# A change to a kernel

A Trainium2 kernel in raw Bass. Each change is traced through the code before it is run; then its result is given, and at the end why.

## The inputs

From the reference program:

~~~python
D_MODEL = 1024
BATCH = 1
SEQ = 256
DEPTH = 2
N_EVEN = (DEPTH + 1) // 2
N_ODD = DEPTH // 2
EPS = 1e-6
GM_GROUPS = 4
GM_CH = D_MODEL // 8
GM_WIDTH = GM_GROUPS * GM_CH
GM_CHUNK = 128
POOL_WINDOWS = (2, 4, 8, 16)
POOL_GROUPS = len(POOL_WINDOWS)
POOL_CH = D_MODEL // 8
POOL_WIDTH = POOL_GROUPS * POOL_CH
POOL_MAXW = max(POOL_WINDOWS)
EVEN_IN = 2 * GM_WIDTH + POOL_WIDTH
EVEN_MIX = GM_WIDTH + POOL_WIDTH
DA_HEADS = D_MODEL // 128
DA_QK_DIM = 64
DA_V_DIM = 2 * DA_QK_DIM
DA_Q_WIDTH = DA_HEADS * 2 * DA_QK_DIM
DA_V_WIDTH = DA_HEADS * DA_V_DIM
ODD_IN = 2 * DA_Q_WIDTH + DA_V_WIDTH
Q_BLOCK = 128
ROPE_THETA = 10000.0
PEER_HEADS = 8
PEER_NKEYS = 128
PEER_EXPERTS = PEER_NKEYS * PEER_NKEYS
PEER_QDIM = 256
PEER_HALF = PEER_QDIM // 2
PEER_TOPK = 16
PEER_TOKEN_BLOCK = 128
DEPTH_2 = 1
N_MEM = 256
D_MIX = D_MODEL
HEAD_DIM = 64
RET_WIDTH = D_MIX // 2
RWKV_WIDTH = D_MIX - RET_WIDTH
RET_HEADS = RET_WIDTH // HEAD_DIM
RWKV_HEADS = RWKV_WIDTH // HEAD_DIM
def setup_inputs(seed=0):
    out = dict(first_inputs(seed))
    for name, value in second_inputs(seed + 1).items():
        if name != "x":
            out[name + "_2"] = value
    return out
def setup_inputs(seed=0):
    import zlib
    import numpy as np
    out = dict(_drawn_inputs(seed))
    spreads = {}
    factors = {'norm_mix': 3.981,
     'norm_ffn': 3.41,
     'ev_g_v': 8.0,
     'ev_b_s': 7.454,
     'ev_pool_scale': 6.049,
     'od_lam_q1': 8.0,
     'od_g_sub': 7.06,
     'ret_gn_w_2': 2.876,
     'ret_gn_b_2': 7.042,
     'rwkv_w_up_2': 8.0,
     'rwkv_a0_2': 3.865,
     'rwkv_a_up_2': 3.745,
     'rwkv_k_k_2': 3.352,
     'rwkv_k_a_2': 2.755,
     'rwkv_gn_w_2': 3.26,
     'rwkv_gn_b_2': 7.379,
     'norm_xattn_2': 8.0,
     'norm_mem_2': 7.089,
     'norm_mlp_2': 5.928}
    for name, (base, spread) in spreads.items():
        noise = np.random.default_rng([zlib.crc32(name.encode()), seed]).standard_normal(out[name].shape)
        drawn = base * np.exp(spread * noise) if base else spread * noise
        out[name] = __import__('jax').numpy.asarray(drawn.astype(out[name].dtype))
    for name, factor in factors.items():
        out[name] = (out[name] * factor).astype(out[name].dtype)
    return out
~~~

## The kernel

This version passes the check below. Parts that the changes do not touch are left out, as marked.

~~~python
import math
import numpy as np
import concourse.bass as bass
from concourse import mybir
F32 = mybir.dt.float32
F32R = mybir.dt.float32r
I32 = mybir.dt.int32
U32 = mybir.dt.uint32
ALU = mybir.AluOpType
ACT = mybir.ActivationFunctionType
AX_X = mybir.AxisListType.X
P = 128
D = 1024
KB = D // P
T = 256
TT = T // P
BANK = 512
RING = 4
HEADS, TOPK, KEYS = 8, 16, 128
CHUNK = 64
# ... lines 21 to 29 left out
def shape_constants():
# ... lines 31 to 39 left out
    half = (p % 32).astype(np.float32)
# ... lines 41 to 50 left out
    at = 0
# ... lines 52 to 61 left out
    attn_mask = np.concatenate([diag, np.zeros((P, P), np.float32), diag], axis=1)
    decay = np.zeros((P, 8, 3 * P), np.float64)
    j = p[:, None]
    for h in range(8):
        lg = np.log(1.0 - 2.0 ** (-5.0 - h))
        i0 = np.arange(T)[None, :]
# ... lines 68 to 80 stand in the diff
    return {
        "resident": resident, "even_mask": even_mask, "inv_count": inv_count.reshape(P, -1),
        "attn_mask": attn_mask, "decay": decay.reshape(P, -1).astype(np.float32),
        "rwkv_masks": rwkv_masks, "reset": reset,
# ... lines 85 to 87 left out
        self.sem = nc.alloc_semaphore(name)
        self.base = 0
    def at(self, n):
        return n + self.base
    def close(self, raised):
        self.base += raised
class Chain:
    def __init__(self, signal, engine):
        self.steps, self.engine, self.n = signal, engine, 0
# ... lines 97 to 102 left out
        self.tiles, self.count, self.first = tiles, count, first
def view(t, at, n, w):
    return t[:, at:at + n * w].rearrange("p (n w) -> p n w", w=w)
# ... lines 106 to 108 left out
        self.at = sb("pick_at", [P, TT, 2, TOPK], U32)
        self.at_f = sb("pick_at_f", [P, TT, 2, TOPK])
        self.sums = sums
# ... lines 112 to 125 left out
class Core:
    def __init__(self, nc, dram):
# ... lines 128 to 138 left out
        self.scratch = over("scratch", [P, 2 * KB * T], F32, h_at)
# ... lines 140 to 151 left out
        self.work = sb("work", [P, 512])
        self.squares = sb("squares", [P, 2, T])
        self.kept = sb("kept", [P, 16 * T])
        self.kv = view(self.kept, 0, 16, T)
        self.later = view(self.kept, 0, 2, D)
# ... lines 157 to 162 stand in the diff
        self.mod = sb("mod", [P, 2, 48])
        self.gain = sb("gain", [P, 4, KB])
        self.trig = sb("trig", [P, 4, T])
        self.pick = Picks(sb, self.kept[:, 3 * D + RING * P:4 * D].rearrange("p (t a b) -> p t a b", t=TT, a=TOPK))
        self.banks = nc.alloc_psum_tensor("bank", [P, 8 * BANK], F32)
        self.bank = [self.banks[:, i * BANK:(i + 1) * BANK] for i in range(8)]
# ... lines 169 to 171 left out
    def sig(self, name):
        if name not in self.flags:
            self.flags[name] = Signal(self.nc, name)
        return self.flags[name]
    def c(self, name):
        a, b = CONST[name]
        return self.const[:, a:b]
# ... lines 179 to 181 left out
    def keep_warm(self, count, bank=7):
        for _ in range(count):
            self.nc.tensor.matmul(self.bank[bank][:], self.c("zeros"), self.const[:, 0:BANK], start=True, stop=True)
    def add_segment(self, name):
        tiles = self.dram[name]
        first = self.segments[-1].first + self.segments[-1].count if self.segments else 0
# ... lines 188 to 254 left out
        sums = self.bank[4][:, 0:T]
# ... lines 256 to 266 left out
        return self.nc.scalar.activation(root, root, ACT.Exp, scale=-0.5)
# ... lines 268 to 284 left out
    def product(self, out, slot, rhs, k, start, stop):
        high, low = self.high[:, slot, k * P:(k + 1) * P], self.low[:, slot, k * P:(k + 1) * P]
        skip = not (start or stop)
        mm = None
# ... lines 289 to 295 stand in the diff
        multiplied, rounded, lowered = sig("norm_scaled"), sig("norm_rounded"), sig("norm_lowered")
        seg, k = self.take_segment()
        following = self.segments[k + 1] if (squares is not None or aside_act is not None) and k + 1 < len(self.segments) else None
        blocks = seg.count // groups
        per_turn = RING * groups
        scaled = view(self.arena, 0, KB, T)
        with nc.Block() as block:
            @block.sync
            def _(sp):
                for dst, name in loads:
                    sp.dma_start(dst, self.dram[name]).then_inc(loaded.sem, 16)
# ... lines 307 to 372 left out
            def _(act):
# ... lines 374 to 379 left out
                if halves is not None:
                    self.make_high(act, seg, 0, 0)
                    for n in range(KB // 2):
                        if first is not None:
                            act.wait_ge(multiplied.sem, multiplied.at(n + 1))
                        nc.scalar.activation(pair(self.h_high, n), pair(halves, n), ACT.Identity).then_inc(rounded.sem, 1)
                    self.make_high(act, seg, 0, 1)
                    self.make_high(act, seg, 0, 2)
                if norm is not None:
                    shift = norm[2]
                    for c in range(KB):
                        act.wait_ge(multiplied.sem, multiplied.at(c + 1))
# ... lines 392 to 397 stand in the diff
                    if done:
# ... lines 399 to 403 left out
                    elif following:
                        self.make_high(act, following, 0, n + RING - 1 - seg.count)
# ... lines 406 to 411 stand in the diff
            def _(dve):
                finish, make = take_out(dve) if engine == "vector" else nothing, make_low(dve)
# ... lines 414 to 416 left out
                if halves is not None:
                    if first is not None:
                        first(0).then_inc(multiplied.sem, 1)
                    self.make_low(dve, seg, 0, 0)
                    for n in range(KB // 2):
                        if first is not None and n + 1 < KB // 2:
                            first(n + 1).then_inc(multiplied.sem, 1)
# ... lines 424 to 428 left out
                if norm is not None:
                    src, gain, shift, by = norm
# ... lines 431 to 470 left out
    def copy_to(self, dst, func=ACT.Identity, offset=0):
        return lambda n, bank: self.nc.scalar.activation(dst[:, n + offset, :], bank, func)
    def add_to_x(self, gate=None):
        def fn(n, bank):
            x = self.x[:, n, :]
            if gate is None:
                return self.nc.vector.tensor_tensor(x, bank, x, ALU.add)
            return self.nc.vector.scalar_tensor_tensor(out=x, in0=bank, scalar=gate(n), in1=x, op0=ALU.mult, op1=ALU.add)
        return fn
    def load(self, eng, pairs):
        loaded = self.sig("small_loaded")
        for dst, name in pairs:
            eng.dma_start(dst, self.dram[name]).then_inc(loaded.sem, 16)
        eng.wait_ge(loaded.sem, loaded.at(16 * len(pairs)))
        return 16 * len(pairs)
# ... lines 486 to 492 stand in the diff
    if n < EARLY_MODS:
        n = (n - FIRST_MODS) % 16
        return core.arena[:, (16 + n) * D:(17 + n) * D]
    return core.later[:, n % 2, :]
def load_modulations(core, sp, q):
    first = FIRST_MODS + 4 * q
    buffer = core.arena[:, (16 + 4 * (q % 4)) * D:(20 + 4 * (q % 4)) * D].rearrange("p (n c) -> p n c", n=4)
    tiles = core.dram["ada_first"][first:first + 4].rearrange("n p c -> p n c")
    sp.dma_start(buffer, tiles).then_inc(core.sig(f"mod_chunk{q}_loaded").sem, 16)
def modulations(core, dve, blocks):
    nc, sig = core.nc, core.sig
    step, weighed = sig("mod_step"), sig("mod_weighed")
    link = Chain(step, dve)
    mod = core.mod[:].rearrange("p l n -> p (l n)")
    def biased(first, last):
        part = mod[:, first:last]
        link(nc.vector.tensor_tensor(part, part, core.col("ada_b")[:, first:last], ALU.add))
    def gain(layer, which, name):
        scale = core.mod[:, layer, (3 * which + 1) * KB:(3 * which + 2) * KB]
        link(nc.vector.scalar_tensor_tensor(out=core.gain[:, 2 * layer + which, :], in0=scale, scalar=1.0,
                                            in1=core.col(f"{name}{layer}"), op0=ALU.add, op1=ALU.mult))
    for n in blocks:
        if n < FIRST_MODS:
            dve.wait_ge(sig(f"mod{n}_loaded").sem, 16)
        elif n < EARLY_MODS:
            dve.wait_ge(sig(f"mod_chunk{(n - FIRST_MODS) // 4}_loaded").sem, 16)
        else:
            dve.wait_ge(sig(f"mod_slot{n % 2}_loaded").sem, 16 * ((n - EARLY_MODS) // 2 + 1))
        block = modulation_block(core, n)
        i = nc.vector.scalar_tensor_tensor(out=block, in0=block, scalar=1.0, in1=core.silu[:], op0=ALU.mult, op1=ALU.mult,
# ... lines 523 to 528 stand in the diff
            biased(0, 2 * KB)
            gain(0, 0, "norm_mix")
        elif n == 3 * KB - 1:
            biased(2 * KB, 3 * KB)
# ... lines 533 to 541 stand in the diff
def load_later_modulation(core, eng, n):
    if n >= 2 * MODS:
        return
    i = n - EARLY_MODS
    if i >= 2:
        eng.wait_ge(core.sig("mod_weighed").sem, i - 1)
# ... lines 548 to 554 stand in the diff
        eng.dma_start(table[c], zeros).then_inc(cleared.sem, 16)
class MemoryProjection:
    def __init__(self, core):
        self.core = core
        self.seg, k = core.take_segment()
        self.following = core.segments[k + 1]
        self.used, self.kept = core.sig("tiles_used"), core.sig("memory_kept")
# ... lines 562 to 580 left out
        core = self.core
# ... lines 582 to 591 left out
        core = self.core
# ... lines 593 to 595 left out
def setup(core):
    nc, sig = core.nc, core.sig
    row_loaded, cols_loaded, tables = sig("row_loaded"), sig("cols_loaded"), sig("tables_loaded")
    silu_kept = sig("silu_kept")
    with nc.Block() as block:
# ... lines 601 to 614 left out
        def _(act):
# ... lines 616 to 624 left out
            for k in range(KB):
                core.square_apart(act, view(core.scratch, 0, KB, T), core.x, k)
            core.take_root(act, core.work[:, 0:T])
# ... lines 628 to 634 stand in the diff
            core.sum_parts(pe, view(core.scratch, 0, KB, T))
            core.keep_warm(12)
        @block.vector
        def _(dve):
            nc.vector.memset(core.scratch[:, 9 * T:9 * T + 1], 0.0).then_inc(sig("bank_free").sem, RING)
            nc.vector.memset(core.scratch[:, 10 * T:10 * T + 1], 0.0).then_inc(sig("tiles_used").sem, RING)
# ... lines 641 to 647 left out
def angle_parts(core):
    A = core.arena
# ... lines 650 to 656 left out
    for which, freq in enumerate(("inv_freq_a", "inv_freq_b")):
# ... lines 658 to 682 left out
        mm = core.nc.tensor.transpose(dst_banks[n // 4][:, (n % 4) * P:(n % 4 + 1) * P], block, core.c("ident"))
        if n % 4 == 3 or n == len(src) - 1:
            mm.then_inc(raised.sem, 1)
def token_major(core, jobs, aside=None):
    nc, sig = core.nc, core.sig
    turned, kept = sig("turned"), sig("turned_kept")
    groups = []
    for src, dst in jobs:
        blocks = src.shape[1]
# ... lines 692 to 714 left out
    nc, sig, A = core.nc, core.sig, core.arena
    proj = view(A, 2048, 12, T)
# ... lines 717 to 719 left out
    centred, squares, tokens = view(A, 5120, 4, T), view(A, 6144, 4, T), view(A, 7168, 2, 4 * P)
# ... lines 721 to 723 left out
    mask, cat = A[:, 13952:14080], view(A, 14336, 8, T)
# ... lines 725 to 728 left out
    wide = [P, 4, T]
    root = core.work[:, 0:T]
# ... lines 731 to 786 left out
    token_major(core, [(centred, tokens)], aside=lambda dve: modulations(core, dve, range(30, 34)))
# ... lines 788 to 820 left out
def mixer_norm(core, layer):
    return core.x, core.gain[:, 2 * layer, :], core.mod[:, layer, 0:KB], core.work[:, 0:T]
# ... lines 823 to 827 left out
    nc, sig, A = core.nc, core.sig, core.arena
    queries, keys = view(A, 0, 16, T), view(A, 4096, 16, KEYS)
    loads = [(A[:, 4096:4096 + 16 * KEYS], f"peer_keys{layer}")]
# ... lines 831 to 836 left out
    scored, kept = sig("keys_scored"), sig("key_scores_kept")
# ... lines 838 to 871 left out
    sums = lambda n: b.sums[:, n].rearrange("p a b -> p (a b)")
# ... lines 873 to 947 left out
def load_gates(core, sp, layer, n):
    slot = n % RING
    if n >= RING:
        weighed = core.sig("acts_weighed")
# ... lines 952 to 959 left out
def peer_scores(core, layer):
    nc, sig = core.nc, core.sig
    used, free, step, picked = sig("tiles_used"), sig("bank_free"), sig("dve_step"), sig("experts_picked")
    exped, gated, turned, cleared = sig("gates_exped"), sig("gates_ready"), sig("turned"), sig("table_cleared")
# ... lines 964 to 971 left out
    with nc.Block() as block:
# ... lines 973 to 979 stand in the diff
        @block.tensor
# ... lines 981 to 993 left out
        def _(act):
            for n in range(P):
                act.wait_ge(used.sem, seg.first + RING + n + 1)
# ... lines 997 to 1002 left out
                if ahead in exp_at:
# ... lines 1004 to 1011 stand in the diff
            scatter_gates(core, pool, layer, range(SCATTERED_EARLY))
        @block.vector
# ... lines 1014 to 1024 stand in the diff
                    total = b.total[:, 0:1] if h < HEADS else b.total[:, HEADS:2 * HEADS]
# ... lines 1026 to 1046 left out
def peer_weigh(core, layer):
    nc, sig, b = core.nc, core.sig, core.pick
# ... lines 1049 to 1052 left out
    groups, ring, size = P // 4, 4, [P, 4, P]
    scattered, gated, cleared = sig("gates_scattered"), sig("gates_ready"), sig("table_cleared")
# ... lines 1055 to 1141 left out
def peer_output(core, layer):
    nc, sig = core.nc, core.sig
    used, summed, rounded, split = sig("tiles_used"), sig("experts_summed"), sig("act_rounded"), sig("act_split")
    early, late, turned = sig("early_tokens_kept"), sig("late_tokens_kept"), sig("turned")
    kept = sig("x_kept")
    seg, k = core.take_segment()
    following = core.segments[k + 1]
    beside = layer == 0
# ... lines 1150 to 1152 left out
    halves = [slice(h * BANK, (h + 1) * BANK) for h in range(2)]
    squares = view(core.arena, 4096, KB, T)
    weighed = sig("acts_weighed")
    mem_loaded, mem_squared, mem_added, mem_summed, mem_logged = (
        sig(n) for n in ("mem_loaded", "mem_squared", "mem_added", "mem_summed", "mem_logged"))
    mem_total = core.work[:, T:2 * T]
    with nc.Block() as block:
# ... lines 1160 to 1206 left out
        def _(act):
            ahead = RING - 1
            for n in range(P):
                if n >= ahead:
                    act.wait_ge(used.sem, seg.first + RING + n - ahead + 1)
# ... lines 1212 to 1219 stand in the diff
                    if m >= 2:
# ... lines 1221 to 1223 left out
            if not beside:
                act.wait_ge(mem_summed.sem, 1)
                nc.scalar.activation(mem_total, core.bank[0][:, 0:T], ACT.Ln, bias=core.c("eps"), scale=1.0 / D).then_inc(mem_logged.sem, 1)
                act.wait_ge(mem_logged.sem, 1)
                nc.scalar.activation(mem_total, mem_total, ACT.Exp, scale=-0.5).then_inc(mem_logged.sem, 1)
            for h in range(2):
                act.wait_ge(summed.sem, summed.at(h + 1))
                nc.scalar.activation(tokens[:, 0, halves[h]], out[h][:], ACT.Identity).then_inc(early.sem, 1)
            core.make_high(act, following, 0, 0)
            core.make_high(act, following, 0, 1)
            for d in range(KB):
                core.square_apart(act, squares, core.x, d, kept)
            core.make_high(act, following, 0, 2)
# ... lines 1237 to 1243 stand in the diff
                slot = n % RING
# ... lines 1245 to 1288 left out
def rope(core, src, dst, pairs, cos, sin, clearing=False, memory=None):
    nc, sig = core.nc, core.sig
    swapped, taken, straight = sig("halves_swapped"), sig("halves_taken"), sig("straight_ready")
    step = sig("dve_step")
    two = [P, 2, T]
    cosb, sinb = (a.unsqueeze(1).to_broadcast(two) for a in (cos, sin))
    side = core.scratch[:, 0:4 * BANK].rearrange("p (b n t) -> p b n t", b=4, n=2)
    with nc.Block() as block:
# ... lines 1297 to 1318 left out
                clear_table(core, act, 1)
# ... lines 1320 to 1326 stand in the diff
        @block.vector
# ... lines 1328 to 1341 left out
def block_rms(core, src, blocks, ones, count, eps, squares, root, centre=None, memory=None, tiles=(), highs=(), lows=()):
    nc, sig = core.nc, core.sig
# ... lines 1344 to 1399 left out
def odd_mixer(core):
    nc, sig, A = core.nc, core.sig, core.arena
    proj, turned, tokens, o = view(A, 0, 24, T), view(A, 6144, 16, T), view(A, 10240, 2, 8 * P), view(A, 12288, 8, T)
    squares, root = view(A, 14336, 8, T), view(A, 16384, 8, T)
    mask = A[:, 18432:18432 + 384]
    probs = A[:, 18816:18816 + 2 * 768].rearrange("p (b m k) -> p b m k", b=2, m=2)
    combined, combined_T = view(A, 20352, 2, 384), view(A, 21120, 2, 384)
# ... lines 1407 to 1413 stand in the diff
    with nc.Block() as block:
# ... lines 1415 to 1418 left out
        def _(dve):
# ... lines 1420 to 1423 left out
            nc.vector.tensor_scalar(gain, core.col("od_g_sub"), 1.0 - LAM_INIT, None, ALU.mult).then_inc(sig("lam_summed").sem, 1)
# ... lines 1425 to 1435 left out
    scored, peaked, exped, weighed, flipped, kept, mixed = (sig(x) for x in (
        "heads_scored", "heads_peaked", "heads_exped", "heads_weighed", "heads_flipped", "flips_kept", "heads_mixed"))
    scored_taken, mixed_taken = sig("scores_taken"), sig("mixed_taken")
    of = lambda a, h, m, i: a[:, 4 * (h % 2) + 2 * i + m:4 * (h % 2) + 2 * i + m + 1]
    sums = lambda h, m, i: of(total, h, m, i)
    minus_peak = lambda h, m, i: of(peak, h, m, i)
    span = (slice(0, P), slice(P, 3 * P))
    with nc.Block() as block:
# ... lines 1444 to 1465 left out
                    mm = nc.tensor.transpose(flips[:, at * P:(at + 1) * P], w[:, c * P:(c + 1) * P], core.c("ident"))
# ... lines 1467 to 1514 left out
        def _(act):
            for h in range(HEADS + 1):
# ... lines 1517 to 1527 left out
                if h < HEADS:
                    act.wait_ge(flipped.sem, flipped.at(h + 1))
                    src, dst = core.bank[4 + h % 2], combined_T[:, h % 2]
                    nc.scalar.activation(dst, src[:, 0:384], ACT.Identity).then_inc(kept.sem, 1)
    step.close(step.used)
    for s in (scored, peaked, exped, weighed, flipped, kept, mixed, scored_taken, mixed_taken):
        s.close(HEADS)
    block_rms(core, o, 8, "ones", P, core.c("eps"), squares, root)
# ... lines 1536 to 1542 stand in the diff
    with nc.Block() as block:
        @block.vector
        def _(dve):
            for k in range(KB):
                nc.vector.scalar_tensor_tensor(out=core.x[:, k, :], in0=core.x[:, k, :], scalar=core.col(gain, k), in1=root,
                                               op0=ALU.mult, op1=ALU.mult).then_inc(kept.sem, 1)
# ... lines 1549 to 1561 left out
def second_projection(core):
    nc, sig = core.nc, core.sig
    multiplied, rounded = sig("mem_scaled"), sig("mem_rounded")
    scaled, gain, root = view(core.arena, 14592, KB, T), core.col("norm_mem_2"), core.work[:, T:2 * T]
# ... lines 1566 to 1581 left out
    core.linear("scalar", core.copy_to(view(core.arena, 0, 32, T)), norm=plain_norm(core, "norm_mix_2"), aside=on_vector,
                aside_act=on_scalar)
# ... lines 1584 to 1589 left out
def retention(core, memory):
    nc, sig, A = core.nc, core.sig, core.arena
    proj, turned, tokens = view(A, 0, 31, T), view(A, 10496, 8, T), view(A, 12544, 2, 4 * P)
# ... lines 1593 to 1597 left out
    differ, scaled, shift = sig("shift_differences"), sig("shifts_scaled"), view(A, 22784, 15, T)
    on_pool = range(8, 15)
    mu = lambda b: core.col("rwkv_mu_2", b) if b < 14 else core.col("rwkv_mu_tail")[0:32]
# ... lines 1601 to 1607 stand in the diff
        def _(sp):
            n[0] = core.load(sp, [(A[:, 13568:13568 + 8 * 384], "decay")] + later)
            memory.load(sp, 1, 2)
        @block.gpsimd
        def _(pool):
# ... lines 1613 to 1615 left out
            i.then_inc(scaled.sem, 1)
            pool.wait_ge(scaled.sem, scaled.at(1))
# ... lines 1618 to 1620 left out
        def _(pe):
            for h in range(8):
                half = slice(64 * (h % 2), 64 * (h % 2) + 64)
# ... lines 1624 to 1630 left out
            for h in range(8):
                half = slice(64 * (h % 2), 64 * (h % 2) + 64)
# ... lines 1633 to 1668 left out
    centred, squares, root = view(A, 13568, 4, T), view(A, 14592, 4, T), view(A, 15616, 4, T)
# ... lines 1670 to 1694 left out
def rwkv(core, memory):
    nc, sig, A = core.nc, core.sig, core.arena
    proj, cat = view(A, 0, 31, T), view(A, 20736, 8, T)
    step = sig("dve_step")
    spots = [8192 + 1024 * i for i in range(12)] + [22784 + 1024 * i for i in range(4)] + [1024 * i for i in range(4)] + [30976]
# ... lines 1700 to 1704 left out
    sig_w, a, gate, kk, squares, norm = area(0), area(2), area(3), area(4), area(5), area(6)
    hidden, sums = sig("hidden_ready"), sig("low_rank_ready")
# ... lines 1707 to 1800 left out
    upto, before, inverse, rest = area(7), area(8), area(9), area(10)
    a_in, b_out, k_out, r_in, b_end, k_end = area(5), area(6), area(9), area(7), area(11), area(12)
# ... lines 1803 to 1805 left out
    with nc.Block() as block:
# ... lines 1807 to 1833 left out
        def _(act):
            act.wait_ge(exped.sem, exped.at(1))
            for dst, src, scale in ((upto, decay_sum, 1.0), (before, before, 1.0), (inverse, decay_sum, -1.0), (rest, rest, 1.0)):
                nc.scalar.activation(dst, src, ACT.Exp, scale=scale).then_inc(exped.sem, 1)
# ... lines 1838 to 1843 left out
    bonus_terms = logs
# ... lines 1845 to 1854 stand in the diff
    Q_c = Q.rearrange("p n (c k) -> p n c k", c=CHUNKS)
    eye2 = core.c("eye2")
    full, out_ready = sig("products_ready"), sig("products_kept")
    def tile(t):
# ... lines 1859 to 1961 stand in the diff
                dve.wait_ge(full.sem, full.at(1))
                nc.vector.tensor_copy(LV, core.bank[0][:].rearrange("p (h k) -> p h k", h=8)).then_inc(out_ready.sem, 1)
                for g in range(2):
                    dve.wait_ge(full.sem, full.at(2 + g))
                    nc.vector.tensor_copy(both[:, 4 * g:4 * g + 4, :], bank4(1 + g)).then_inc(out_ready.sem, 1)
                for c in range(2):
                    dve.wait_ge(full.sem, full.at(4 + c))
                    chunk = 2 * t + c
                    for b in range(4):
                        nc.vector.scalar_tensor_tensor(out=M_T_c[:, b, chunk, :], in0=eye2,
                                                       scalar=core.work[:, b * CHUNKS + chunk:b * CHUNKS + chunk + 1],
                                                       in1=core.bank[3 + c][:, b * 64:(b + 1) * 64], op0=ALU.mult, op1=ALU.add)
                    nc.vector.tensor_copy(Q_c[:, :, chunk, :], core.bank[3 + c][:, T:2 * T].rearrange("p (n k) -> p n k", n=4))
                dve.wait_ge(full.sem, full.at(6))
                nc.vector.tensor_tensor(R2[:, :, tk], r_in[:, :, tk], bank4(5), ALU.add)
                nc.vector.tensor_copy(y[:, :, tk], bank4(6))
        full.close(6)
        out_ready.close(3)
    for t in range(TT):
        tile(t)
    states = view(A, spots[8], 12, 64)
    state = lambda c: states[:, 4 * (c - 1):4 * c, :]
    part = lambda h: slice(64 * (h % 2), 64 * (h % 2) + 64)
    with nc.Block() as block:
        @block.tensor
        def _(pe):
            for c in range(1, CHUNKS):
                pe.wait_ge(out_ready.sem, out_ready.at(c))
# ... lines 1990 to 2014 left out
    centred, squares, root = area(0), area(1), area(2)
# ... lines 2016 to 2053 left out
    nc, sig, A = core.nc, core.sig, core.arena
# ... lines 2055 to 2061 left out
    scored, peaked, exped, weighed, flipped, kept, mixed, mixed_taken = (sig(x) for x in (
        "heads_scored", "heads_peaked", "heads_exped", "heads_weighed", "heads_flipped", "flips_kept", "heads_mixed", "mixed_taken"))
# ... lines 2064 to 2172 left out
        at = COLS_AT[0]
# ... lines 2174 to 2178 left out
    for layer in range(2):
# ... lines 2180 to 2199 left out
    for layer in range(2):
# ... lines 2201 to 2211 left out
    out["od_lam"] = np.ascontiguousarray(np.tile(np.stack(
        [i[f"od_lam_{n}"].reshape(64) for n in ("q1", "k1", "q2", "k2")])[None], (P, 1, 1)))
# ... lines 2214 to 2241 left out
    stored, scaled = core.sig("stored"), core.sig("norm_scaled")
    gain, root = core.col("norm_final_2"), core.work[:, 0:T]
# ... lines 2244 to 2255 left out
def program(nc, dram, out, steps=STEPS, source=None):
    core = Core(nc, dram)
    for name in SEGMENTS:
        core.add_segment(name)
    for _, step in steps:
# ... lines 2261 to 2279 left out
~~~

## The check

Each version is built for the chip and then run in the instruction-level simulator with its race detector on. The run must end, and the outputs must be finite and agree with the reference within bounds. A version can fail by a data race, a semaphore race, a deadlock, NaN or inf, wrong values, a read of memory that it has not written, or a refusal by the build. The simulator fills memory that was never written with NaN and refuses most reads of bytes that still belong to an earlier tile.

## Change 1, to the kernel above

~~~diff
--- before.py
+++ after.py
@@ -68,13 +68,12 @@
         decay[:, h, 0:T] = np.where(i0 >= j, np.exp(lg * np.maximum(i0 - j, 0)), 0.0) / 8.0
         i1 = np.arange(P)[None, :]
         decay[:, h, T:] = np.where(i1 >= j, np.exp(lg * np.maximum(i1 - j, 0)), 0.0) / 8.0
+    row, column = p[:, None] % CHUNK, np.arange(CHUNK)[None, :]
     levels = []
     for lv in range(6):
         b = 2 ** lv
-        levels.append((t // (2 * b) == s // (2 * b)) & (s // b == t // b + 1) & (s // CHUNK == t // CHUNK))
-    chunk_same = s // CHUNK == t // CHUNK
-    before = (s < t) & chunk_same
-    upto = (s <= t) & chunk_same
+        levels.append((column // (2 * b) == row // (2 * b)) & (row // b == column // b + 1))
+    before, upto = row < column, row <= column
     rwkv_masks = np.concatenate([np.concatenate(levels, 1), before, upto], 1).astype(np.float32)
     reset = np.ones((P, 4 * T), np.float32)
     reset[:, ::CHUNK] = 0.0
@@ -157,6 +156,7 @@
         self.mem = view(self.kept, 0, KB, T)
         self.silu = self.kept[:, 2 * D:3 * D]
         self.gates = view(self.kept, 3 * D, RING, P)
+        self.zeros = self.kept[:, 3 * D:4 * D]
         self.table = [nc.dram_tensor(f"gate_table{layer}", (P * P * P, 1), F32, kind="Internal").ap() for layer in range(2)]
         self.const = sb("const", [P, dram["resident"].shape[1]])
         self.cols = sb("cols", [P, dram["cols"].shape[1]])
@@ -289,7 +289,7 @@
         for i, (w, x) in enumerate(((high, rhs[0]), (high, rhs[1]), (low, rhs[0]))):
             mm = self.nc.tensor.matmul(out, w, x, start=(start and i == 0), stop=(stop and i == 2), skip_group_check=skip)
         return mm
-    def linear(self, engine, take, groups=1, rhs=None, loads=(), aside=None, per_tile=1, norm=None, squares=None, root=None, aside_act=None, halves=None, first=None):
+    def linear(self, engine, take, groups=1, rhs=None, loads=(), aside=None, per_tile=1, norm=None, squares=None, root=None, aside_act=None, issue=None, halves=None, first=None):
         nc, sig = self.nc, self.sig
         free, used, loaded = sig("bank_free"), sig("tiles_used"), sig("small_loaded")
         rhs_high, rhs_low = rhs or (self.h_high, self.h_low)
@@ -392,6 +392,7 @@
                         bias = 0.0 if shift is None else shift[:, c:c + 1]
                         nc.scalar.activation(self.h_high[:, c, :], scaled[:, c, :], ACT.Identity, bias=bias).then_inc(rounded.sem, 1)
                 steps = iter(()) if aside_act is None else aside_act(act)
+                issued = iter(()) if issue is None else issue(act)
                 for n in range(seg.count):
                     last = n + 1 == seg.count
                     done = (n + 1) % groups == 0
@@ -406,6 +407,7 @@
                     if squares is not None and done and not last:
                         self.square(act, squares, n // groups, free if squares is self.x else None)
                     next(steps, None)
+                    next(issued, None)
                 if squares is not None:
                     self.take_root(act, root)
             @block.vector
@@ -486,7 +488,10 @@
 MODS = 6 * KB
 FIRST_MODS = 2 * KB
 EARLY_MODS = 5 * KB
-LATER = 2 * MODS - EARLY_MODS
+IN_KEYS, IN_VALUES, IN_ODD = 12, 28, 12
+MIXED_BY = EARLY_MODS + IN_KEYS + IN_VALUES
+ODD_BY = MIXED_BY + IN_ODD
+KEYS_FROM = P - 2 * IN_KEYS
 def modulation_block(core, n):
     if n < FIRST_MODS:
         return core.arena[:, n * D:(n + 1) * D]
@@ -523,6 +528,9 @@
                                            accum_out=mod[:, n:n + 1])
         if n + 1 in (2 * KB, 3 * KB, 5 * KB, 2 * MODS):
             link(i)
+        elif n + 1 == MIXED_BY:
+            i.then_inc(weighed.sem, 1)
+            dve.wait_ge(weighed.sem, n + 1 - EARLY_MODS)
         elif n >= EARLY_MODS:
             i.then_inc(weighed.sem, 1)
         if n == 2 * KB - 1:
@@ -533,9 +541,11 @@
         elif n == 5 * KB - 1:
             biased(3 * KB, 5 * KB)
             gain(0, 1, "norm_ffn")
+        elif n == MIXED_BY - 1:
+            biased(EARLY_MODS, MIXED_BY)
+            gain(1, 0, "norm_mix")
         elif n == 2 * MODS - 1:
-            biased(EARLY_MODS, 2 * MODS)
-            gain(1, 0, "norm_mix")
+            biased(MIXED_BY, 2 * MODS)
             gain(1, 1, "norm_ffn")
         yield
     step.close(link.n)
@@ -548,7 +558,7 @@
     eng.dma_start(modulation_block(core, n), core.dram["ada_later"][i]).then_inc(core.sig(f"mod_slot{n % 2}_loaded").sem, 16)
 CLEARINGS = 4
 def clear_table(core, eng, layer):
-    cleared, zeros = core.sig("table_cleared"), core.later[:, 0, :].unsqueeze(1).to_broadcast([P, P * P // D // CLEARINGS, D])
+    cleared, zeros = core.sig("table_cleared"), core.zeros.unsqueeze(1).to_broadcast([P, P * P // D // CLEARINGS, D])
     table = core.table[layer].rearrange("(p c n w) o -> c p n (w o)", p=P, c=CLEARINGS, w=D)
     eng.wait_ge(core.sig("zeros_made").sem, layer + 1)
     for c in range(CLEARINGS):
@@ -628,7 +638,7 @@
             core.first_parts(act, "high")
         @block.gpsimd
         def _(pool):
-            nc.gpsimd.memset(core.later[:, 0, :], 0.0).then_inc(sig("zeros_made").sem, 1)
+            nc.gpsimd.memset(core.zeros, 0.0).then_inc(sig("zeros_made").sem, 1)
         @block.tensor
         def _(pe):
             pe.wait_ge(tables.sem, 16)
@@ -973,7 +983,6 @@
         @block.sync
         def _(sp):
             if layer == 0:
-                sp.wait_ge(cleared.sem, 16 * CLEARINGS)
                 for n in range(EARLY_MODS, EARLY_MODS + 2):
                     load_later_modulation(core, sp, n)
             core.stream(sp, seg, k)
@@ -1004,8 +1013,8 @@
                     h = exp_at[ahead]
                     act.wait_ge(picked.sem, picked.at(h + 1))
                     nc.scalar.activation(gates(h), gates(h), ACT.Exp).then_inc(exped.sem, 1)
-                if layer == 0 and n % RING == RING - 1 and 3 <= n // RING < LATER // 2 + 3:
-                    load_later_modulation(core, act, EARLY_MODS + n // RING - 1)
+                if layer == 0 and n >= KEYS_FROM and n % 2 == 0:
+                    load_later_modulation(core, act, EARLY_MODS + 2 + (n - KEYS_FROM) // 2)
         @block.gpsimd
         def _(pool):
             pool.wait_ge(cleared.sem, 16 * CLEARINGS * (layer + 1))
@@ -1014,11 +1023,12 @@
         def _(dve):
             link = Chain(step, dve)
             picking = (i for t in range(TT) for h in range(HEADS) for i in pick_experts(core, link, scores, t, h))
-            steps = modulations(core, dve, range(EARLY_MODS, EARLY_MODS + LATER // 2))
+            steps = modulations(core, dve, range(EARLY_MODS, EARLY_MODS + IN_KEYS))
             done, all_steps = 0, TT * HEADS * PICK_STEPS
+            dve.wait_ge(cleared.sem, 16 * CLEARINGS * (layer + 1))
             for n in range(RING - 1, P):
                 core.make_low(dve, seg, n - n % RING, n % RING)
-                if layer == 0 and n >= 10 and n % RING == 2:
+                if layer == 0 and n >= KEYS_FROM and n % 2 == 0:
                     next(steps, None)
                 if n in gate_at:
                     h = gate_at[n]
@@ -1212,8 +1222,8 @@
                     core.make_high(act, seg, n - n % RING, n % RING)
                 act.wait_ge(weighed.sem, weighed.at(n + 1))
                 nc.scalar.activation(core.act_high[:, n % RING, :], acts[:, n, :], ACT.Identity).then_inc(rounded.sem, 1)
-                if beside and n >= 12 and n % 4 == 0:
-                    load_later_modulation(core, act, EARLY_MODS + LATER // 2 + n // 4 - 1)
+                if beside and n >= 12 and n % 4 == 0 and n // 4 - 1 < IN_VALUES + 2:
+                    load_later_modulation(core, act, EARLY_MODS + IN_KEYS + n // 4 - 1)
                 if not beside and n >= 40 and n % 8 == 0 and n // 8 - 5 < KB:
                     m = n // 8 - 5
                     act.wait_ge(mem_loaded.sem, 16)
@@ -1237,7 +1247,7 @@
             core.take_root(act, core.work[:, 0:T])
         @block.vector
         def _(dve):
-            steps = modulations(core, dve, range(EARLY_MODS + LATER // 2, 2 * MODS))
+            steps = modulations(core, dve, range(EARLY_MODS + IN_KEYS, MIXED_BY))
             for n in range(P):
                 if n + 1 < P and n + 1 >= WEIGHED_EARLY:
                     weigh(core, dve, acts, n + 1)
@@ -1320,7 +1330,7 @@
         @block.gpsimd
         def _(pool):
             if clearing:
-                nc.gpsimd.memset(core.later[:, 0, :], 0.0).then_inc(sig("zeros_made").sem, 1)
+                nc.gpsimd.memset(core.zeros, 0.0).then_inc(sig("zeros_made").sem, 1)
             for n in range(pairs):
                 nc.gpsimd.tensor_tensor(dst[:, 2 * n:2 * n + 2, :], src[:, 2 * n:2 * n + 2, :], cosb, ALU.mult) \
                     .then_inc(straight.sem, 1)
@@ -1407,7 +1417,18 @@
     lam = A[:, 21888:21888 + 256].rearrange("p (n d) -> p n d", n=4)
     peak, total, minus_lam = A[:, 22144:22152], A[:, 22152:22160], A[:, 22160:22164]
     product, gain = A[:, 22164:22164 + 64], A[:, 22228:22229]
-    core.linear("scalar", core.copy_to(proj), loads=[(mask, "attn_mask"), (lam, "od_lam")], norm=mixer_norm(core, 1))
+    def every_second(dve, blocks):
+        for _ in modulations(core, dve, blocks):
+            yield
+            yield
+    def loads(act, blocks):
+        for n in blocks:
+            yield
+            load_later_modulation(core, act, n)
+            yield
+    core.linear("scalar", core.copy_to(proj), loads=[(mask, "attn_mask"), (lam, "od_lam")], norm=mixer_norm(core, 1),
+                aside=lambda dve: every_second(dve, range(MIXED_BY, ODD_BY)),
+                issue=lambda act: loads(act, range(MIXED_BY + 2, ODD_BY + 2)))
     rope(core, proj[:, 0:16], turned, 8, core.trig[:, 1, :], core.trig[:, 0, :], clearing=True)
     token_major(core, [(proj[:, 16:24], tokens)])
     step, act_step = sig("dve_step"), sig("lam_exped")
@@ -1536,7 +1557,9 @@
     def scaled(n):
         part = o[:, 2 * n:2 * n + 2, :]
         return nc.vector.scalar_tensor_tensor(out=part, in0=part, scalar=gain, in1=root[:, 2 * n:2 * n + 2, :], op0=ALU.mult, op1=ALU.mult)
-    core.linear("vector", halves=o, first=scaled, take=core.add_to_x(lambda n: core.mod[:, 1, n + 2 * KB:n + 2 * KB + 1]), squares=core.x, root=core.work[:, 0:T])
+    core.linear("vector", halves=o, first=scaled, take=core.add_to_x(lambda n: core.mod[:, 1, n + 2 * KB:n + 2 * KB + 1]), squares=core.x, root=core.work[:, 0:T],
+                aside=lambda dve: every_second(dve, range(ODD_BY, 2 * MODS)),
+                issue=lambda act: loads(act, range(ODD_BY + 2, 2 * MODS)))
 def norm_in_place(core, gain):
     nc, kept = core.nc, core.sig("x_kept")
     root, squares = core.work[:, 0:T], view(core.arena, 4096, KB, T)
@@ -1601,7 +1624,7 @@
     rows = lambda x, b: x[0:P if b < 14 else 32, b, :]
     p = proj[:, 16:31]
     later = [(A[:, 31744:31744 + 512], "rwkv_up"), (A[:, 32256:32768], "rwkv_g_up"), (core.scratch[0:32, 3584:4096], "rwkv_g_up_tail"),
-             (core.scratch[:, 2048:2048 + 8 * P], "rwkv_masks")]
+             (core.scratch[:, 2048:2048 + 8 * CHUNK], "rwkv_masks")]
     n = [0]
     with nc.Block() as block:
         @block.sync
@@ -1845,10 +1868,11 @@
     a_tok, b_tok, k_tok, v_tok = (view(A, spots[i], 2, 4 * P) for i in (0, 1, 2, 14))
     token_major(core, [(a_in, a_tok), (b_end, b_tok), (k_end, k_tok), (v, v_tok)], aside=lambda dve: memory.lows(dve, 12, 13, 14))
     wide = lambda at: view(A, at, 8, P)
-    masks = view(core.scratch, 2048, 8, P)
-    NT, inv, inv_T = wide(spots[8]), wide(spots[10]), wide(spots[11])
-    M1, LT = wide(spots[12]), wide(spots[15])
-    RB, RK = wide(spots[16]), wide(spots[17])
+    narrow = lambda at: view(A, at, 8, CHUNK)
+    masks = view(core.scratch, 2048, 8, CHUNK)
+    NT, inv, inv_T = narrow(spots[8]), narrow(spots[10]), narrow(spots[11])
+    M1, LT = narrow(spots[12]), narrow(spots[15])
+    RB, RK = narrow(spots[16]), narrow(spots[17])
     LV, both = view(core.scratch, 0, 8, 64), wide(spots[18])
     M_T, Q, R2, y = area(19), area(4), area(20), view(core.scratch, 1024, 4, T)
     M_T_c = M_T.rearrange("p n (c k) -> p n c k", c=CHUNKS)
@@ -1859,103 +1883,109 @@
         tk = slice(t * P, (t + 1) * P)
         half = lambda h: slice(64 * (h % 2), 64 * (h % 2) + 64)
         hc = lambda h: slice(h * 64, (h + 1) * 64)
-        mask = lambda i: masks[:, i, :].unsqueeze(1).to_broadcast([P, 4, P])
+        rows = lambda c: slice(CHUNK * c, CHUNK * (c + 1))
+        of_chunk = lambda c: slice(t * P + CHUNK * c, t * P + CHUNK * (c + 1))
+        mask = lambda i, heads=4: masks[:, i, :].unsqueeze(1).to_broadcast([P, heads, CHUNK])
         kinds = [(b_out, a_in, NT, 6), (k_out, a_in, LT, 6), (b_out, r_in, RB, 7), (k_out, r_in, RK, 7)]
         bank4 = lambda i: core.bank[i][:].rearrange("p (h k) -> p h k", h=4)
+        half4 = lambda i: core.bank[i][:, 0:4 * CHUNK].rearrange("p (h k) -> p h k", h=4)
         with nc.Block() as block:
             @block.tensor
             def _(pe):
                 for n, (left, right, _, _) in enumerate(kinds):
-                    for g in range(2):
-                        for h in range(g, 8, 2):
-                            mm = nc.tensor.matmul(core.bank[2 * n + g][:, (h // 2) * P:(h // 2 + 1) * P], left[half(h), h // 2, tk],
-                                                  right[half(h), h // 2, tk], start=True, stop=True)
-                        mm.then_inc(full.sem, 1)
+                    for h in range(8):
+                        for c in range(2):
+                            mm = nc.tensor.matmul(core.bank[n][rows(c), hc(h)], left[half(h), h // 2, of_chunk(c)],
+                                                  right[half(h), h // 2, of_chunk(c)], start=True, stop=True, skip_group_check=True)
+                    mm.then_inc(full.sem, 1)
             @block.vector
             def _(dve):
                 for n, (_, _, dst, which) in enumerate(kinds):
-                    for g in range(2):
-                        dve.wait_ge(full.sem, full.at(2 * n + g + 1))
-                        nc.vector.tensor_tensor(dst[:, g:8:2, :], bank4(2 * n + g), mask(which), ALU.mult)
+                    dve.wait_ge(full.sem, full.at(n + 1))
+                    nc.vector.tensor_tensor(dst, core.bank[n][:].rearrange("p (h k) -> p h k", h=8), mask(which, 8), ALU.mult)
             @block.gpsimd
             def _(pool):
                 for g in range(8):
-                    nc.gpsimd.tensor_copy(inv[:, g, :], core.c("ident"))
-                    nc.gpsimd.tensor_copy(inv_T[:, g, :], core.c("ident"))
-        full.close(8)
+                    nc.gpsimd.tensor_copy(inv[:, g, :], eye2)
+                    nc.gpsimd.tensor_copy(inv_T[:, g, :], eye2)
+        full.close(4)
         with nc.Block() as block:
             @block.tensor
             def _(pe):
+                def product(bank, left, right, g):
+                    for h in range(4 * g, 4 * g + 4):
+                        for c in range(2):
+                            mm = nc.tensor.matmul(core.bank[bank + g][rows(c), (h % 4) * CHUNK:(h % 4 + 1) * CHUNK], left[rows(c), h, :],
+                                                  right[rows(c), h, :], start=True, stop=True, skip_group_check=True)
+                    return mm
                 for level in range(6):
                     for g in range(2):
                         if level:
                             pe.wait_ge(out_ready.sem, out_ready.at(4 * (level - 1) + 2 + g + 1))
-                        for h in range(4 * g, 4 * g + 4):
-                            mm = nc.tensor.matmul(core.bank[g][:, (h % 4) * P:(h % 4 + 1) * P], NT[:, h, :], inv[:, h, :],
-                                                  start=True, stop=True)
-                        mm.then_inc(full.sem, 1)
+                        product(0, NT, inv, g).then_inc(full.sem, 1)
                     for g in range(2):
                         pe.wait_ge(out_ready.sem, out_ready.at(4 * level + g + 1))
-                        for h in range(4 * g, 4 * g + 4):
-                            c = slice((h % 4) * P, (h % 4 + 1) * P)
-                            if 0 < level < 5:
-                                nc.tensor.matmul(core.bank[2 + g][:, c], inv_T[:, h, :], M1[:, h, :], start=True, stop=True)
-                            mm = nc.tensor.matmul(core.bank[4 + g][:, c], M1[:, h, :], inv_T[:, h, :], start=True, stop=True)
-                        mm.then_inc(full.sem, 1)
+                        if 0 < level < 5:
+                            product(2, inv_T, M1, g)
+                        product(4, M1, inv_T, g).then_inc(full.sem, 1)
             @block.vector
             def _(dve):
                 for level in range(6):
                     for g in range(2):
                         dve.wait_ge(full.sem, full.at(4 * level + g + 1))
-                        nc.vector.tensor_tensor(M1[:, 4 * g:4 * g + 4, :], bank4(g), mask(level), ALU.mult).then_inc(out_ready.sem, 1)
+                        nc.vector.tensor_tensor(M1[:, 4 * g:4 * g + 4, :], half4(g), mask(level), ALU.mult).then_inc(out_ready.sem, 1)
                     for g in range(2):
                         dve.wait_ge(full.sem, full.at(4 * level + 2 + g + 1))
                         s = slice(4 * g, 4 * g + 4)
                         if level < 5:
-                            nc.vector.tensor_tensor(inv[:, s, :], inv[:, s, :], bank4(2 + g) if level else M1[:, s, :], ALU.add)
-                        nc.vector.tensor_tensor(inv_T[:, s, :], inv_T[:, s, :], bank4(4 + g), ALU.add).then_inc(out_ready.sem, 1)
+                            nc.vector.tensor_tensor(inv[:, s, :], inv[:, s, :], half4(2 + g) if level else M1[:, s, :], ALU.add)
+                        nc.vector.tensor_tensor(inv_T[:, s, :], inv_T[:, s, :], half4(4 + g), ALU.add).then_inc(out_ready.sem, 1)
         full.close(24)
         out_ready.close(24)
         with nc.Block() as block:
             @block.tensor
             def _(pe):
                 for h in range(8):
-                    mm = nc.tensor.matmul(core.bank[0][:, hc(h)], LT[:, h, :], v_tok[:, t, hc(h)], start=True, stop=True)
+                    for c in range(2):
+                        mm = nc.tensor.matmul(core.bank[0][rows(c), hc(h)], LT[rows(c), h, :], v_tok[rows(c), t, hc(h)],
+                                              start=True, stop=True, skip_group_check=True)
                 mm.then_inc(full.sem, 1)
                 for g in range(2):
                     for h in range(4 * g, 4 * g + 4):
                         at = (h % 4) * P
-                        mm = nc.tensor.matmul(core.bank[1 + g][:, at + 64:at + P], inv_T[:, h, :], a_tok[:, t, hc(h)], start=True, stop=True)
-                core.keep_warm(1)
+                        for c in range(2):
+                            nc.tensor.matmul(core.bank[1 + g][rows(c), at + 64:at + P], inv_T[rows(c), h, :], a_tok[rows(c), t, hc(h)],
+                                             start=True, stop=True, skip_group_check=True)
                 pe.wait_ge(out_ready.sem, out_ready.at(1))
                 for g in range(2):
                     for h in range(4 * g, 4 * g + 4):
                         at = (h % 4) * P
-                        mm = nc.tensor.matmul(core.bank[1 + g][:, at:at + 64], inv_T[:, h, :], LV[:, h, :], start=True, stop=True)
+                        for c in range(2):
+                            mm = nc.tensor.matmul(core.bank[1 + g][rows(c), at:at + 64], inv_T[rows(c), h, :], LV[rows(c), h, :],
+                                                  start=True, stop=True, skip_group_check=True)
                     mm.then_inc(full.sem, 1)
-                core.keep_warm(1)
                 pe.wait_ge(out_ready.sem, out_ready.at(3))
                 for c in range(2):
-                    rows = slice(64 * c, 64 * c + 64)
                     for h in range(8):
                         at = slice((h // 2) * 64, (h // 2) * 64 + 64)
-                        nc.tensor.matmul(core.bank[3 + c][half(h), at], both[rows, h, 64:P], b_tok[rows, t, hc(h)],
+                        nc.tensor.matmul(core.bank[3 + c][half(h), at], both[rows(c), h, 64:P], b_tok[rows(c), t, hc(h)],
                                          start=True, stop=True, skip_group_check=True)
                     for h in range(8):
                         at = slice(T + (h // 2) * 64, T + (h // 2) * 64 + 64)
-                        nc.tensor.matmul(core.bank[3 + c][half(h), at], b_tok[rows, t, hc(h)], both[rows, h, 0:64],
+                        nc.tensor.matmul(core.bank[3 + c][half(h), at], b_tok[rows(c), t, hc(h)], both[rows(c), h, 0:64],
                                          start=True, stop=False, skip_group_check=True)
-                        mm = nc.tensor.matmul(core.bank[3 + c][half(h), at], k_tok[rows, t, hc(h)], v_tok[rows, t, hc(h)],
+                        mm = nc.tensor.matmul(core.bank[3 + c][half(h), at], k_tok[rows(c), t, hc(h)], v_tok[rows(c), t, hc(h)],
                                               start=False, stop=True, skip_group_check=True)
                     mm.then_inc(full.sem, 1)
                 for h in range(8):
-                    at = slice((h // 2) * P, (h // 2 + 1) * P)
-                    nc.tensor.matmul(core.bank[5][half(h), at], both[:, h, 64:P], RB[:, h, :], start=True, stop=True,
-                                     skip_group_check=True)
-                    nc.tensor.matmul(core.bank[6][half(h), at], both[:, h, 0:64], RB[:, h, :], start=True, stop=False,
-                                     skip_group_check=True)
-                    mm = nc.tensor.matmul(core.bank[6][half(h), at], v_tok[:, t, hc(h)], RK[:, h, :], start=False, stop=True,
-                                          skip_group_check=True)
+                    for c in range(2):
+                        at = slice((h // 2) * P + CHUNK * c, (h // 2) * P + CHUNK * (c + 1))
+                        nc.tensor.matmul(core.bank[5][half(h), at], both[rows(c), h, 64:P], RB[rows(c), h, :], start=True, stop=True,
+                                         skip_group_check=True)
+                        nc.tensor.matmul(core.bank[6][half(h), at], both[rows(c), h, 0:64], RB[rows(c), h, :], start=True, stop=False,
+                                         skip_group_check=True)
+                        mm = nc.tensor.matmul(core.bank[6][half(h), at], v_tok[rows(c), t, hc(h)], RK[rows(c), h, :], start=False,
+                                              stop=True, skip_group_check=True)
                 mm.then_inc(full.sem, 1)
             @block.vector
             def _(dve):
~~~

### Trace

1. Hunks in order.
   - `shape_constants`: RWKV masks go from 128 to 64 columns each.
   - `self.zeros` is new: `kept[:, 3*D:4*D]`, over the gates ring and the pick sums.
   - `linear` gains `issue`, a generator on the scalar engine stepped once per tile.
   - Constants: `MIXED_BY` = 40+12+28 = 80, `ODD_BY` = 92, `KEYS_FROM` = 104.
   - `modulations`: block 79 increments `weighed` and waits. Biases split at 80.
   - `clear_table` and both memsets move to `core.zeros`.
   - `peer_scores`: sync drops the `cleared` wait, vector gains one. Loads and steps run at even n from 104.
   - `peer_output`: blocks 52..79. `odd_mixer`: 80..91 and 92..95.
   - `rwkv`: narrow buffers; products by 64-row chunk; banks 0..3 for the four kinds; two `keep_warm(1)` calls removed.

2. Do the masks keep their meaning? Old `before` was `s < t`, new is `row < column`, so s is the row. The levels `s // b == t // b + 1` become `row // b == column // b + 1`, the same orientation. Chunk sameness is now implied by storage. There are 6+2 masks of 64 columns, 512 in all, and the load names `8 * CHUNK`. `view(core.scratch, 2048, 8, CHUNK)` agrees.

3. Does `zeros` collide with live data? It spans 3072..4096. Gates take 3072..3584 and pick sums 3584..4096. `silu` is 2048..3072 and `later` is 0..2048, both clear of it. The clearing DMA reads zeros, and the first pick write on vector follows `dve.wait_ge(cleared.sem, 16 * CLEARINGS * (layer + 1))`: 64, then 128. The gpsimd scatter has the same wait. Sync may drop its wait because `later[:, 0, :]` no longer holds zeros. For layer 1 the memset runs in `rope`, after layer 0's gates were used. The lines that issue layer 0's clearing are left out, though gpsimd already waited for it.

4. Modulation counts in `peer_scores`. Sync loads 40 and 41. Scalar loads 42 at n=104, a middle one 47 at n=114, and 53 at n=126. Load 42 waits for `weighed` 1, and vector weighs block 40 at n=104, before the tensor engine can use tile 104 that scalar waits for. Load 53 waits for 12, which is block 51, vector's twelfth step at n=126. Vector's block 42 at n=108 needs scalar's load at n=104, one ring behind. No cycle.

5. `peer_output`: loads at n=12..120 in fours are 28, `52 + n//4 - 1` giving 54..81. At n=124, `n // 4 - 1` is 30, not below 30. Load 81 waits for `weighed` 40. Block 79 increments to 40, and `dve.wait_ge(weighed.sem, n + 1 - EARLY_MODS)` asks for 40. `biased(40, 80)` covers the layer 0 gate at 40..47 and the layer 1 mixer at 48..71. `step.close(link.n)` needs the generator resumed once after its last yield; the vector stepping lines are left out, so this stays open.

6. `odd_mixer` first projection: 3072/128 = 24 tiles. `every_second` runs a block at tiles 0, 2, ..., 22, giving 80..91. `loads` yields first, so load 82 comes at tile 1 waiting for 41 (block 80, vector tile 0), a middle load 87 comes at tile 11, and load 93 comes at tile 23 waiting for 52 (block 91, tile 22). In the second projection, 8 tiles run 92..95, with loads 94 and 95 at tiles 1 and 3. Slot semaphore for block 95: 16*28, and slot 1 has had 28 loads. `gain(1, 1)` reads 80..87 after `biased(80, 96)`. The FFN gate at 88..95 is first needed in layer 1's expert stage. The order holds.

7. Narrow RWKV algebra. `inv` starts as `eye2`, already used as a [P, 64] operand against `M_T_c`, so its shape fits. `product` reads `left[rows(c), h, :]` and writes partitions `rows(c)`: array row tile c goes to output half c, so the two row tiles reach different quadrants. `full` rises 4 then 24, and the waits top out at 4*5+2+2 = 24. `LV` and both `inv_T` products have this diagonal form too. Removing `keep_warm` removes no increment.

8. Do the four kinds keep it? The new line is `core.bank[n][rows(c), hc(h)], left[half(h), h // 2, of_chunk(c)]`. The contraction partitions are `half(h)`. For n=0, h=0, c=0: input partitions 0..63, row tile 0, output bank 0 partitions 0..63, columns 0..63. For h=1, c=0: input partitions 64..127, row tile 64, output bank 0 partitions 0..63, columns 64..127. Different row tiles, same bank, same quadrants. The middle trip h=4 then h=5 and the last h=6 then h=7 repeat this.

9. Is anything between them? Between h=0,c=0 and h=1,c=0 stands only h=0,c=1, with no wait. The PSUM page of the Trainium skill says two TensorE writes from different row tiles of one tiling mode into one bank and quadrant collide, raising an error at four or more fp32 columns, and that software must order them. Here there are 64 columns. Issue order does not cover it, since the tensor engine page says matmuls in distinct row groups run concurrently. The removed code wrote `bank[2 * n + g]` with `for h in range(g, 8, 2)`, giving each bank one row tile. That separation is gone.

10. Are there other places? The `bank[3 + c]` products use row tile c for bank 3+c, separate. The new output loop writes `core.bank[5][half(h), at]` from `both[rows(c), h, 64:P]` with c innermost: h=0,c=0 uses row tile 0 and h=0,c=1 row tile 64, both into bank 5 partitions 0..63. Bank 6 likewise. The old form contracted all 128 partitions at once. This is a second instance of step 8's fault.

11. Values otherwise: bank 6's `start=True` for c=1 clears bits over the half, but the c=0 pair was issued complete, so in program order the sums are right. If bank collisions across row tiles are not modelled by the checker, nothing printed gives wrong numbers.

12. Weighing: the scheduling and zeros moves close, except the unseen `close` in step 5. The fault found is unordered writes from two row tiles into one bank and quadrant, met first in the four-kind products and again in banks 5 and 6. It is present on every schedule. The forecast is a PSUM bank conflict, with doubt about whether the detector covers tensor-against-tensor row tiles.

Verdict before the run: it fails with a data race (chance of passing: 43 in 100).

### Result

The version failed with a data race.

~~~text
PsumBankConflict: PSUM bank conflict (core 0): PE WRITE(bank) and the earlier PE WRITE(bank) both use PSUM bank 0, partitions 0-31, and nothing orders them: the earlier instruction is PE instruction #13074 and engine PE is only synchronized with PE instructions through #13073. PSUM collision: two Tensor Engine matmuls from different row tiles (stationary operands at SBUF partitions 0 and 64, tiling mode 64x64) write the same PSUM bank quadrant (partitions 0-63 and 0-63) without ordering. The PE array runs different row tiles of one tiling mode concurrently; on trn2 this is NRT error 1004 (PSUM_COLLISION) at 4 or more fp32 columns per matmul and silently wrong sums at 1-2 columns.
Prior Instruction I-15814 :  PE Matmult out=[dt.float32@bank_set:[[4096, 64], [1, 64]]] in=[dt.float32@arena_set+13312:[[32768, 64], [1, 64]], dt.float32@arena_set+14336:[[32768, 64], [1, 64]]] start_tensor_calc=True stop_tensor_calc=True tile_size=(64, 64) tile_position=(0, 0) 
Current Instruction I-15816 :  PE Matmult out=[dt.float32@bank_set+64:[[4096, 64], [1, 64]]] in=[dt.float32@arena_set+2110464:[[32768, 64], [1, 64]], dt.float32@arena_set+2111488:[[32768, 64], [1, 64]]] start_tensor_calc=True stop_tensor_calc=True tile_size=(64, 64) tile_position=(64, 0) 
~~~

## Trying a fix

Steps 8 to 10 found it. I-15814 is `h=0, c=0` (tile_position (0, 0)), I-15816 is `h=1, c=0` (tile_position (64, 0)), both in bank 0. Each bank needs one row tile per quadrant, in the kinds products and in banks 5 and 6.

~~~diff
--- before.py
+++ after.py
@@ -1894,14 +1894,16 @@
             def _(pe):
                 for n, (left, right, _, _) in enumerate(kinds):
-                    for h in range(8):
-                        for c in range(2):
-                            mm = nc.tensor.matmul(core.bank[n][rows(c), hc(h)], left[half(h), h // 2, of_chunk(c)],
-                                                  right[half(h), h // 2, of_chunk(c)], start=True, stop=True, skip_group_check=True)
-                    mm.then_inc(full.sem, 1)
+                    for g in range(2):
+                        for h in range(g, 8, 2):
+                            for c in range(2):
+                                mm = nc.tensor.matmul(core.bank[2 * n + g][rows(c), hc(h // 2)], left[half(h), h // 2, of_chunk(c)],
+                                                      right[half(h), h // 2, of_chunk(c)], start=True, stop=True, skip_group_check=True)
+                        mm.then_inc(full.sem, 1)
             @block.vector
             def _(dve):
                 for n, (_, _, dst, which) in enumerate(kinds):
-                    dve.wait_ge(full.sem, full.at(n + 1))
-                    nc.vector.tensor_tensor(dst, core.bank[n][:].rearrange("p (h k) -> p h k", h=8), mask(which, 8), ALU.mult)
+                    for g in range(2):
+                        dve.wait_ge(full.sem, full.at(2 * n + g + 1))
+                        nc.vector.tensor_tensor(dst[:, g:8:2, :], half4(2 * n + g), mask(which), ALU.mult)
             @block.gpsimd
             def _(pool):
@@ -1909,5 +1911,5 @@
                     nc.gpsimd.tensor_copy(inv[:, g, :], eye2)
                     nc.gpsimd.tensor_copy(inv_T[:, g, :], eye2)
-        full.close(4)
+        full.close(8)
         with nc.Block() as block:
             @block.tensor
@@ -1980,10 +1982,11 @@
                 for h in range(8):
                     for c in range(2):
-                        at = slice((h // 2) * P + CHUNK * c, (h // 2) * P + CHUNK * (c + 1))
-                        nc.tensor.matmul(core.bank[5][half(h), at], both[rows(c), h, 64:P], RB[rows(c), h, :], start=True, stop=True,
+                        at = slice((h // 2) * 64, (h // 2) * 64 + 64)
+                        y_at = slice(T + (h // 2) * 64, T + (h // 2) * 64 + 64)
+                        nc.tensor.matmul(core.bank[5 + c][half(h), at], both[rows(c), h, 64:P], RB[rows(c), h, :], start=True, stop=True,
                                          skip_group_check=True)
-                        nc.tensor.matmul(core.bank[6][half(h), at], both[rows(c), h, 0:64], RB[rows(c), h, :], start=True, stop=False,
+                        nc.tensor.matmul(core.bank[5 + c][half(h), y_at], both[rows(c), h, 0:64], RB[rows(c), h, :], start=True, stop=False,
                                          skip_group_check=True)
-                        mm = nc.tensor.matmul(core.bank[6][half(h), at], v_tok[rows(c), t, hc(h)], RK[rows(c), h, :], start=False,
+                        mm = nc.tensor.matmul(core.bank[5 + c][half(h), y_at], v_tok[rows(c), t, hc(h)], RK[rows(c), h, :], start=False,
                                               stop=True, skip_group_check=True)
                 mm.then_inc(full.sem, 1)
@@ -2004,6 +2007,7 @@
                     nc.vector.tensor_copy(Q_c[:, :, chunk, :], core.bank[3 + c][:, T:2 * T].rearrange("p (n k) -> p n k", n=4))
                 dve.wait_ge(full.sem, full.at(6))
-                nc.vector.tensor_tensor(R2[:, :, tk], r_in[:, :, tk], bank4(5), ALU.add)
-                nc.vector.tensor_copy(y[:, :, tk], bank4(6))
+                for c in range(2):
+                    nc.vector.tensor_tensor(R2[:, :, of_chunk(c)], r_in[:, :, of_chunk(c)], half4(5 + c), ALU.add)
+                    nc.vector.tensor_copy(y[:, :, of_chunk(c)], core.bank[5 + c][:, T:2 * T].rearrange("p (n k) -> p n k", n=4))
         full.close(6)
         out_ready.close(3)
~~~

Bank `2 * n + g` now takes only row tile `64 * g`, and bank `5 + c` only row tile `64 * c` in the `R2` and `y` products. Eight increments meet waits up to 8 and `full.close(8)`. Bank `5 + c` holds 256 columns for `R2` and 256 for `y`; every accumulating pair is issued back to back, so the next `start=True` clears bits only of finished sums. The remaining risk is a modulation fault behind left-out lines, such as the open close of `mod_step`. Chance of passing: 78 in 100.

The patched version passed the check.

The run confirms the split of the kinds products and of the `R2` and `y` products together, neither tested alone; it was not run on a chip. The patch cures the fault and keeps the narrow products; the kinds take eight banks and eight masked reads again. The forecast's "takes only row tile `64 * g`" holds only for the kinds block: later `product(0, NT, inv, g)` puts both row tiles in bank `g`, in separate partition halves.

## Why change 1 failed

The rule comes from the message and from the PSUM page of the Trainium skill: different row tiles of one tiling mode may not write one bank and quadrant at once, and software must order them. Disjoint columns do not help. Before the change, `core.bank[2 * n + g]` with `for h in range(g, 8, 2)` gave each bank one row tile, and the products into banks 5 and 6 contracted over all 128 partitions. A chip would be harmed: the page measured error 1004 at four or more fp32 columns, and these matmuls have 64. This kernel on a chip: not run.

The trace in hindsight. The forecast of a PSUM bank conflict was right. Step 8 decided it by naming the reported pair, and step 9 closed it with the missing wait and the lost bank split. One reason in step 4 is false: `core.make_low` for tile 104 stands before `next(steps, None)` in the vector loop, so the weighing of block 40 need not come before the tensor engine uses tile 104. Its conclusion of no cycle does not need that order, since the weighing of block 40 does not wait for scalar's load 42. Step 10 named a second place, banks 5 and 6 with c innermost; the failing run stopped before reaching it, and the patched version no longer has it. The result settles the doubt in steps 11 and 12: the detector does cover tensor-against-tensor row tiles. Steps 3 and 5 rested partly on left-out lines, the layer 0 clearing and the resumption that reaches `step.close(link.n)`; the patched version changes neither, so its pass supports them without proving them. In step 6, at one vector step per tile, the eight tiles of the second projection leave the generator at its yield after block 95, before `step.close(link.n)`.

To carry over. When matmuls are cut into 64-row pieces or their outputs are packed into fewer banks, list for each bank and quadrant the start partition of the contraction operands. Two different row tiles of one tiling mode there with no wait or explicit drain between them can collide, even at disjoint columns.
